# A change to a kernel

A Trainium2 kernel in raw Bass. Each change is traced through the code before it is run; then its result is given, and at the end why.

## The inputs

From the reference program:

~~~python
D_MODEL = 1024
BATCH = 1
SEQ = 512
DEPTH = 2
GRID_W = 64
CTX_LEN = 256
HEAD_DIM = 64
N_Q_HEADS = 8
N_KV_HEADS = 2
Q_GROUP = N_Q_HEADS // N_KV_HEADS
ATTN_W = N_Q_HEADS * HEAD_DIM
KV_W = N_KV_HEADS * HEAD_DIM
POOL_WINDOWS = (2, 4, 8, 16)
N_POOL_GROUPS = len(POOL_WINDOWS)
POOL_W = D_MODEL // 2
POOL_GROUP_W = POOL_W // N_POOL_GROUPS
CONV_W = D_MODEL // 2
CONV_K = 31
N_BRANCHES = 3
Q_END = ATTN_W
K_END = Q_END + KV_W
V_END = K_END + KV_W
P_END = V_END + POOL_W
C_END = P_END + 2 * CONV_W
IN_W = C_END + N_BRANCHES * D_MODEL
D_FF = -(-8 * D_MODEL // (3 * 256)) * 256
Q_BLOCK = 128
ROPE_THETA = 10000.0
EPS = 1e-6
kernel_name = 'hybrid_gqa_pool_conformer_prefix_dit'
_drawn_inputs = setup_inputs
def setup_inputs(seed: int = 0) -> dict:
    key = jax.random.key(seed)
    ks = jax.random.split(key, 32)
    f32 = jnp.float32
    D = D_MODEL
    def nrm(k, shape, scale):
        return jax.random.normal(k, shape, f32) * scale
    return {
        'x': nrm(ks[0], (BATCH, SEQ, D), 1.0),
        'c': nrm(ks[1], (BATCH, D), 1.0),
        'ctx': nrm(ks[2], (BATCH, CTX_LEN, D), 1.0),
        'c_ctx': nrm(ks[3], (D,), 1.0),
        'w_ada': nrm(ks[4], (DEPTH, D, 6 * D), 0.5 * D ** -0.5),
        'b_ada': nrm(ks[5], (DEPTH, 6 * D), 0.01),
        'g_pre1': 1.0 + nrm(ks[6], (DEPTH, D), 0.05),
        'g_post1': 1.0 + nrm(ks[7], (DEPTH, D), 0.05),
        'g_pre2': 1.0 + nrm(ks[8], (DEPTH, D), 0.05),
        'g_post2': 1.0 + nrm(ks[9], (DEPTH, D), 0.05),
        'w_in': nrm(ks[10], (DEPTH, D, IN_W), D ** -0.5),
        'q_norm': 1.0 + nrm(ks[11], (DEPTH, HEAD_DIM), 0.05),
        'k_norm': 1.0 + nrm(ks[12], (DEPTH, HEAD_DIM), 0.05),
        'w_attn_o': nrm(ks[13], (DEPTH, ATTN_W, D), ATTN_W ** -0.5),
        'pool_w': nrm(ks[14], (DEPTH, N_POOL_GROUPS, POOL_GROUP_W, POOL_GROUP_W), POOL_GROUP_W ** -0.5),
        'pool_scale': 1.0 + nrm(ks[15], (DEPTH, POOL_W), 0.05),
        'w_pool_o': nrm(ks[16], (DEPTH, POOL_W, D), POOL_W ** -0.5),
        'conv_dw': nrm(ks[17], (DEPTH, CONV_K, CONV_W), CONV_K ** -0.5),
        'conv_b': nrm(ks[18], (DEPTH, CONV_W), 0.01),
        'conv_ln_g': 1.0 + nrm(ks[19], (DEPTH, CONV_W), 0.05),
        'conv_ln_b': nrm(ks[20], (DEPTH, CONV_W), 0.01),
        'w_conv_o': nrm(ks[21], (DEPTH, CONV_W, D), CONV_W ** -0.5),
        'w_out': nrm(ks[22], (DEPTH, D, D), D ** -0.5),
        'w_ffn_in': nrm(ks[23], (DEPTH, D, 2 * D_FF), D ** -0.5),
        'w_ffn_out': nrm(ks[24], (DEPTH, D_FF, D), D_FF ** -0.5),
    }
def setup_inputs(seed=0):
    import zlib
    import numpy as np
    out = dict(_drawn_inputs(seed))
    spreads = {}
    factors = {'ctx': 4.27,
     'b_ada': 2.752,
     'g_post1': 2.727,
     'g_post2': 2.798,
     'q_norm': 8.0,
     'k_norm': 8.0,
     'pool_scale': 3.311,
     'conv_b': 8.0,
     'conv_ln_g': 4.166,
     'conv_ln_b': 28.013}
    for name, (base, spread) in spreads.items():
        noise = np.random.default_rng([zlib.crc32(name.encode()), seed]).standard_normal(out[name].shape)
        drawn = base * np.exp(spread * noise) if base else spread * noise
        out[name] = __import__('jax').numpy.asarray(drawn.astype(out[name].dtype))
    for name, factor in factors.items():
        out[name] = (out[name] * factor).astype(out[name].dtype)
    return out
~~~

## The kernel

This version passes the check below. Parts that the changes do not touch are left out, as marked.

~~~python
from contextlib import ExitStack
import numpy as np
import concourse.bass as bass
from concourse import mybir
F32 = mybir.dt.float32
F32R = mybir.dt.float32r
ACT = mybir.ActivationFunctionType
ALU = mybir.AluOpType
AX = mybir.AxisListType
P = 128
D = 1024
KT = D // P
CTX, LAT = 256, 512
T = CTX + LAT
LAYERS = 2
HD = 64
HEADS = 8
KV = 2
# ... lines 19 to 45 left out
for _phase, _slabs in (
# ... lines 47 to 50 left out
    for _j, _slab in (_slabs.items() if _phase == "p1" else enumerate(_slabs)):
# ... lines 52 to 63 left out
NTOK = 5 * TT + TT * HEADS
# ... lines 65 to 69 left out
def slab_blocks(s):
# ... lines 71 to 76 left out
    for g, n in enumerate(GROUPS):
# ... lines 78 to 80 left out
def build(nc, io, known):
# ... lines 82 to 86 left out
        def up(self, *name):
            self.n += 1
            if name:
                assert name not in noted, name
                noted[name] = (self.name, self.n)
            return self.sem, 1
# ... lines 93 to 95 left out
    def seen(*name):
        if name not in known:
            assert not known, name
            return tallies["rounded"].sem, 1
        tally, value = known[name]
        return tallies[tally].sem, value
    ctx = ExitStack()
    with ctx:
# ... lines 104 to 117 left out
            [("conv_in", [BR, GW], F32), ("conv_acc", [BR, CW], F32)],
            [("conv_norm", [BR, T], F32)],
            [("merged_l", [KT, T], F32R)])
        pt1h, pt1l, acc, ada_near = overlay(
            "region_acc", 4 * KT * T,
            [("pt1h", [6, LAT], F32R), ("pt1l", [6, LAT], F32R)],
# ... lines 124 to 134 stand in the diff
             ("dev_l", [T], F32R)],
            [("pad2", [half // 4], F32), ("conv_h", [BR, T], F32R), ("conv_l", [BR, T], F32R)],
            [("merged_h", [KT, T], F32R)],
            [("mid_h", [KT, T], F32R), ("mid_l", [KT, T], F32R)],
            [("norm_tmp", [KT, T], F32)],
            [("pad3", [half // 4], F32), ("x_again", [KT, T], F32)],
# ... lines 141 to 151 left out
        t1, t2, t3 = (sb(n, [800]) for n in ("t1", "t2", "t3"))
# ... lines 153 to 164 left out
        unit_sum = sb("unit_sum", [HEADS, TT])
# ... lines 166 to 168 left out
        B = psf[:, 2048:3072]
        O = psf[:, 3072:3584]
        DD = psf[:, 3584:4096]
        OD, ODs = psf[:, 3072:4096], (O, DD)
# ... lines 173 to 193 left out
        act_hi = Tally("act_hi")
        act_out = Tally("act_out")
        dve_tmp = Tally("dve_tmp")
        dve_lo = Tally("dve_lo")
        dve_out = Tally("dve_out")
# ... lines 199 to 204 left out
        def at(w, c0, c1):
            return w[:, 256 + c0:256 + c1]
        def units(ly):
            out, b = [], 0
            for h in range(HEADS):
                for q0, nq, nk in ([(CTX, 2, T), (CTX + 2 * P, 2, T)] + ([(0, 1, CTX)] if ly == 0 else [])):
                    out += [(h, q0, nk, q, nq, b) for q in range(nq)]
# ... lines 212 to 217 left out
        tile_bank = {"k": 1, "v": 0, "q0": 0, "q1": 1, "q2": 0, "q3": 1}
        tile_rows = {"k": (acc[:, 0], acc[:, 1], acc[:, 2]), "v": (acc[:, 3],), "q0": (acc[:, 4], acc[:, 5], acc[:, 6]),
                     "q1": (acc[:, 7], t1, t2), "q2": (acc[:, 4], acc[:, 5], acc[:, 6]),
# ... lines 221 to 237 left out
        def value_steps(us):
            todo, out = [], {}
            for u in range(3, len(us) + 3):
                if us[u - 3][3] == us[u - 3][4] - 1:
                    parts = 1 if us[u - 3][2] == CTX else 2
                    todo += [(u - 3, part, parts) for part in range(parts)]
                n = 1 if u < len(us) + 2 else len(todo)
                out[u], todo = todo[:n], todo[n:]
            return out
        def last_unit(us, j):
            return max(u for u, unit in enumerate(us) if unit[0] == 2 * j + 1)
# ... lines 249 to 254 left out
        def q_scale(unit):
            h, q0, nk, q, nq, b = unit
            c = TOK["q"] + (q0 // P + q) * HEADS + h
            return token_rs[:, c:c + HEADS * (q_tiles(unit) - 1) + 1:HEADS]
        def score_tile(u):
            return OD if u == 0 else A[(u + 1) % 2]
        def turned(unit, half):
            n = KT // 2 - 1 if q_tiles(unit) == 1 else CTX // P
            return psf[:, 2048 + LAT * half:2048 + LAT * half + n * P]
        def key_rows(ap, unit, half):
            h, q0, nk, q, nq, b = unit
# ... lines 266 to 273 stand in the diff
        def scaled_tile(n):
            return ns[:, n]
        def factor(ly, st):
            n = T - lo_of(ly)
            c = {"post1": 2048, "post2": 2048, "pre1": 3072, "pre2": 3072 if ly else 2048}[st]
            return psf[:, c:c + n]
# ... lines 280 to 284 left out
        def _(sp):
            total = LAYERS * SLABS
            def spread_inverse_sums(ly):
                lo = lo_of(ly)
                for j in range(BR):
# ... lines 290 to 294 left out
                    sp.wait_ge(inverse_stored, 16 * (HEADS * ly + 2 * j + 2))
                    if j >= 2:
                        sp.wait_ge(*seen("o", ly, j - 2))
                    for p in range(2):
                        row = io["inv"][ly, 2 * j + p:2 * j + p + 1, lo:T].to_broadcast([HD, T - lo])
                        sp.dma_start(inverse_rows(j)[HD * p:HD * (p + 1), lo:T], row).then_inc(inverse_loaded, 16)
# ... lines 301 to 341 left out
        def _(pool):
            def split_run(a, b):
                for s in range(a, b):
                    n = P * slab_blocks(s % SLABS)
                    pool.wait_ge(rounded.sem, s + 1)
                    nc.gpsimd.tensor_tensor(wl[:, s % RING, 0:n], raw[:, s % RAW, 0:n], wh[:, s % RING, 0:n],
                                            ALU.subtract).then_inc(split, 1)
# ... lines 349 to 358 left out
            def add_x(ly, st, lo, k):
# ... lines 360 to 363 left out
                nc.gpsimd.tensor_tensor(x[:, k, lo:T], x_old[:, k, lo:T], acc[:, k, lo:T], ALU.add).then_inc(
                    *pool_norm.up("x", ly, st, k))
            def ff_lows():
                pool.wait_ge(*seen("stat", 0, "pre2"))
                pool.wait_ge(*seen("fh", "shift"))
                nc.gpsimd.tensor_tensor(fl[:, :, 0:2], mod[:, 0, 3 * KT:4 * KT, :], fh[:, :, 0:2],
                                        ALU.subtract).then_inc(*pool_norm.up("fl", "shift"))
                for k in range(KT):
                    pool.wait_ge(*seen("fh", k))
                    pool.wait_ge(*seen("ft", k))
                    nc.gpsimd.tensor_tensor(fl[:, k, 2:2 + T], ns[:, k, :], fh[:, k, 2:2 + T],
                                            ALU.subtract).then_inc(*pool_norm.up("fl", k))
            def lows(ly, st, lo, tiles=range(KT)):
                for k in tiles:
                    pool.wait_ge(*seen("hh", ly, st, k))
                    pool.wait_ge(*seen("tb", ly, st, k))
                    nc.gpsimd.tensor_tensor(hl[:, k, lo:T], scaled_tile(k)[:, lo:T], hh[:, k, lo:T],
                                            ALU.subtract).then_inc(*pool_norm.up("hl", ly, st, k))
# ... lines 382 to 388 left out
            for ly in range(LAYERS):
# ... lines 390 to 393 left out
                for j in range(BR):
                    pool.wait_ge(*seen("free", "pv", ly, us[last_unit(us, j)][5]))
                    pool.wait_ge(inverse_loaded, 16 * (HEADS * ly + 2 * j + 2))
# ... lines 397 to 427 left out
        def _(pe):
# ... lines 429 to 506 left out
                    ins = nc.tensor.matmul(at(B if w == "B" else OD, c0, c1), mat, src(c0, c1), start=True, stop=True)
# ... lines 508 to 573 left out
            for ly in range(LAYERS):
# ... lines 575 to 584 left out
                def head_products(n):
# ... lines 586 to 592 left out
                    col, per = (TOK["k"], 2) if n == "k" else (TOK["q"] + 2 * int(n[1]), HEADS)
# ... lines 594 to 598 left out
                gemm_pair(key_value_pieces(), [(s + i // 4 * 2, s + i // 4 * 2 + 1, i % 4, k) for i, k in enumerate(K_ORDER[ly])],
                          (hh, hl), high_ready, low_ready, after=None if ly else shift_late)
                q_slab("q0")
                head_products("k")
                take("B", "vt", ly)
                pe.wait_ge(*seen("v_rows", ly))
                for k in range(6):
                    ins = nc.tensor.transpose(at(B, k * P, (k + 1) * P), tile_rows["v"][0][:, k * P:(k + 1) * P], ident)
                ins.then_inc(*pe_done.up("vt", ly))
                q_slab("q1")
                spread(0, "k", ly, "k", heads=KV)
                head_products("q0")
# ... lines 611 to 618 left out
                def scores(u):
                    h, q0, nk, q, nq, b = us[u]
# ... lines 621 to 625 left out
                    pieces = ([(0, 0, CTX, 0), (0, CTX, T, CTX)] if nk == T else
                              [(r, 0, CTX, r * CTX) for r in range(2)])
                    for r, c0, c1, to in pieces:
                        for part in range(2):
                            t0 = q0 + (q + r) * P
                            ins = nc.tensor.matmul(
                                at(score_tile(u), to, to + c1 - c0), qs[:, h, t0:t0 + P],
                                kk[:, 2 * (h // 4) + part, c0:c1], start=(part == 0), stop=(part == 1))
                    ins.then_inc(*pe_done.up("scores", ly, u))
                take(1, "cval", ly, 0)
                gemm(A[1], [(s0 + S_CONV + 1, 8)], hh, hl, cols, within={5: lambda: scores(0), 7: lambda: scores(1)})
                def transposes(u):
                    pe.wait_ge(*seen("free", "scores", ly, u))
                    if u == 0:
                        take("B", "turned", ly)
                    n = turned(us[u], 0).shape[1]
                    for half in range(2):
                        take(("B", half), "pt", ly, u, half)
                        for k in range(0, n, P):
                            c = half * n + k
                            ins = nc.tensor.transpose(turned(us[u], half)[:, k:k + P], pr[:, u % 2, c:c + P], ident)
                        ins.then_inc(*pe_done.up("pt", ly, u, half))
                    last_use["B"] = ("pt", ly, u, 1)
                def values(u, part, parts):
                    h, q0, nk, q, nq, b = us[u]
                    if b == 0 and part == 0:
                        take("OD", "pvs", ly)
                        del last_use["OD"]
                    if part == 0:
                        take(("O", b % 2), "pv", ly, b)
                        if b == 0:
                            pe.wait_ge(*seen("tile", ly, "v"))
# ... lines 658 to 668 stand in the diff
                transposes(0)
                for u in range(1, len(us) + 3):
                    if u + 1 < len(us):
                        scores(u + 1)
                    for step in plan.get(u, ()):
                        values(*step)
                    if 2 <= u <= len(us):
                        transposes(u - 1)
                for j in range(1, BR):
# ... lines 678 to 680 left out
                    take(1, "cval", ly, j)
# ... lines 682 to 691 left out
                def pool_product(g):
                    take(1, "pout", ly, g)
                    gemm(A[1], [(s0 + S_STEP["w", g], 1)], dh[:].rearrange("p (a t) -> p a t", a=1),
                         dl[:].rearrange("p (a t) -> p a t", a=1), cols, k_ready=lambda k: seen("dl", ly, g))
                for j in range(KT):
                    branch(0, oh, ol, j, lambda k: seen("ol", ly, k))
# ... lines 698 to 705 left out
                for j in range(KT):
# ... lines 707 to 716 left out
                    gemm(A[1], [(s0 + S_STEP["value", j], 4)], yph, ypl, cols,
                         None if j else lambda k: seen("ypl", ly, k))
                for j in range(KT):
                    branch(2, ych, ycl, j, lambda k: seen("ycl", ly, k))
                for j in range(KT):
                    take(j % 2, "out", ly, j)
                    gemm(A[j % 2], [(s0 + S_OUT + j, 8)], mh, ml, cols,
# ... lines 724 to 734 left out
                for g, nf in enumerate(GROUPS):
# ... lines 736 to 764 left out
        def _(act):
            nxt = [0]
            total = LAYERS * SLABS
            def rounds(s):
                while nxt[0] <= min(s, total - 1):
# ... lines 770 to 774 left out
                    nc.scalar.activation(wh[:, n % RING, 0:nb * P], raw[:, n % RAW, 0:nb * P],
                                         ACT.Copy).then_inc(*rounded.up())
# ... lines 777 to 784 left out
            def first_high():
                act.wait_ge(*seen("spread", 0, "pre1"))
                nc.scalar.activation(t1[:, 0:T], at(A[1], 0, T), ACT.Copy).then_inc(
# ... lines 788 to 811 left out
            def ff_high():
                nc.scalar.activation(fh[:, :, 0:2], mod[:, 0, 3 * KT:4 * KT, :], ACT.Copy).then_inc(
# ... lines 814 to 828 left out
                nc.scalar.activation(x[:, KT - 1, :], factor(0, "pre2"), ACT.Copy).then_inc(*act_out.up("scale"))
# ... lines 830 to 834 left out
            def h_high(ly, st, lo, shift):
                for k in K_ORDER[1]:
                    act.wait_ge(*seen("t", ly, st, k))
                    t = scaled_tile(k)
                    for out, tally, name in ((hh[:, k], act_hi, "hh"), (t, act_tmp, "tb")):
# ... lines 840 to 844 left out
            def y_squares(ly, st, lo, j, src, scale):
                if j >= 2:
                    act.wait_ge(*seen("yadd", ly, st, j - 2))
                nc.scalar.activation((t1, t2)[j % 2][:, lo:T] if j else t3[:, lo:T], src, ACT.Square,
                                     scale=scale).then_inc(*act_tmp.up("ysq", ly, st, j))
            def y_gain_squares(ly, st, lo, j):
# ... lines 851 to 853 left out
                nc.scalar.activation(gsq[:, j % 2, lo:T] if j else at(B, lo, T), acc[:, j, lo:T],
                                     ACT.Square).then_inc(*act_out.up("gsq", ly, st, j))
            def y_gained(ly, st, lo, j, src, which):
                if st == "post2":
                    act.wait_ge(*seen("ysq", ly, st, j))
                for c0, c1, s in chunks(lo):
                    ins = nc.scalar.activation(acc[:, j, c0:c1], src[:, c0 - lo:c1 - lo], ACT.Copy,
# ... lines 861 to 872 left out
            for ly in range(LAYERS):
# ... lines 874 to 881 left out
                def evict(name, gain_col, l0):
# ... lines 883 to 885 left out
                    nc.scalar.activation(scaled[:, l0:T], at(w, l0, T), ACT.Copy,
                                         scale=vec[:, ly, gain_col:gain_col + 1]).then_inc(
                        *act_out.up("free", "gemm", ly, name))
                def q_high(name):
                    act.wait_ge(*seen("roped", ly, name))
                    j, scaled = int(name[1]), tile_rows[name][1]
                    for p in range(2):
                        ins = nc.scalar.activation(qs[64 * p:64 * p + 64, 2 * j + p, lo:T],
                                                   scaled[64 * p:64 * p + 64, lo:T], ACT.Copy)
                    ins.then_inc(*act_hi.up("hi", ly, name))
                rounds(s0 + S_KV + RING + 1)
                act.wait_ge(used, s0 + S_KV + 4)
                evict("k", V_KN, 0)
                result_of(s0 + S_Q)
# ... lines 900 to 907 stand in the diff
                for kv in range(KV):
                    for p in range(2):
                        ins = nc.scalar.activation(kk[64 * p:64 * p + 64, 2 * kv, :],
                                                   tile_rows["k"][1][64 * kv:64 * kv + 64, 0:T], ACT.Copy)
                ins.then_inc(*act_hi.up("hi", ly, "k"))
                q_high("q0")
                result_of(s0 + S_Q + 2)
                act.wait_ge(*seen("tile", ly, "q0"))
# ... lines 916 to 923 left out
                root("q", HEADS * TT, ly, "q", scale=1.0 / HD)
                nc.scalar.activation(t1[:, lo:T], at(A[0], lo, T), ACT.Tanh, scale=0.5).then_inc(
                    *act_out.up("free", "cgate", ly, 0))
                q_high("q3")
                us = units(ly)
                def exponentials(u):
                    h, q0, nk, q, nq, b = us[u]
# ... lines 931 to 933 left out
                    n, c, t = q_tiles(us[u]), 2 * (u % 8), q0 // P + q
                    for r in range(n):
                        nc.scalar.activation(pr[:, u % 2, r * nk:(r + 1) * nk],
                                             at(score_tile(u), r * nk, (r + 1) * nk), ACT.Exp,
                                             bias=ust[:, 1, c + r:c + r + 1], scale=q_scale(us[u])[:, r:r + 1],
                                             accum_out=unit_sum[:, h, t + r:t + r + 1]).then_inc(
# ... lines 940 to 948 stand in the diff
                if ly:
                    act.wait_ge(x_stored, 16 * KT)
                plan = value_steps(us)
                for u in range(1, len(us) + 4):
                    if u < len(us):
                        exponentials(u)
                    if u <= len(us):
                        b = us[u - 1][5]
                        if us[u - 1][3] == 0 and b >= 4:
                            act.wait_ge(*seen("pv", ly, b - 4))
                        for half in range(2):
                            act.wait_ge(*seen("pt", ly, u - 1, half))
                            nc.scalar.activation(key_rows(pt(b)[0], us[u - 1], half), by_key(turned(us[u - 1], half)),
                                                 ACT.Copy).then_inc(*act_hi.up("pth", ly, u - 1, half))
                    for v, part, parts in plan.get(u, ()):
                        if part == parts - 1:
                            h, q0, nk, q, nq, b = us[v]
                            o_out(b, h, q0)
                def o_high(j):
                    act.wait_ge(*seen("o", ly, j))
                    nc.scalar.activation(oh[:, j, lo:T], o_raw[:, j, lo:T], ACT.Copy).then_inc(
                        *act_hi.up("oh", ly, j))
                for j in range(BR - 1):
                    o_high(j)
                for j in range(1, BR):
                    result_of(s0 + S_CONV + 2 * j)
                    act.wait_ge(*seen("free", "cval", ly, j - 1))
                    nc.scalar.activation(t1[:, lo:T], at(A[0], lo, T), ACT.Tanh, scale=0.5).then_inc(
                        *act_out.up("free", "cgate", ly, j))
                    if j == 1:
                        o_high(BR - 1)
                    result_of(s0 + S_CONV + 2 * j + 1)
                def branch(b):
                    for j in range(KT):
# ... lines 983 to 986 left out
                        tt = (t1, t3)[j % 2]
                        nc.scalar.activation(tt[:, lo:T], at(A[0], lo, T), ACT.Tanh, scale=0.5).then_inc(
                            *act_out.up("free", "gate", ly, b, j))
                        rounds(s + RING)
                        if b == 2:
                            act.wait_ge(*seen("macc", ly, j))
                            nc.scalar.activation(mh[:, j, lo:T], acc[:, j, lo:T], ACT.Copy).then_inc(
                                *act_hi.up("mh", ly, j))
                act.wait_ge(*seen("free", "cval", ly, BR - 1))
                branch(0)
                def pool_tanh(j):
                    result_of(s0 + S_STEP["gate", j])
                    if j < 2:
                        act.wait_ge(*seen("dl", ly, 0))
                    else:
                        act.wait_ge(*seen("free", "value", ly, 1, j - 2))
                    nc.scalar.activation((t1, t3)[j % 2][:, lo:T], at(A[0], lo, T), ACT.Tanh, scale=0.5).then_inc(
                        *act_out.up("free", "gate", ly, 1, j))
                for kind, g in POOL_ORDER[:9]:
# ... lines 1006 to 1009 left out
                    if kind == "u":
                        act.wait_ge(*(seen("dev", ly, g + 1) if g < BR - 1 else seen("pads", ly)))
                        for c0, c1, s in cols:
                            u0 = UC if s else UL
                            ins = nc.scalar.activation(t1[:, u0:u0 + c1 - c0], at(A[0], c0, c1), ACT.Copy)
                        ins.then_inc(*act_out.up("free", "pin", ly, g))
# ... lines 1016 to 1019 left out
                        for c0, c1, s in cols:
                            u0 = UC if s else UL
                            ins = nc.scalar.activation(dh[:, c0:c1], d[:, u0:u0 + c1 - c0], ACT.Copy)
                        ins.then_inc(*act_hi.up("dh", ly, g))
                    else:
                        nc.scalar.activation(yph[:, g, lo:T], at(A[1], lo, T), ACT.Copy,
                                             scale=vec[:, ly, V_PS + g:V_PS + g + 1]).then_inc(
                            *act_hi.up("yph", ly, g))
# ... lines 1028 to 1043 left out
                def ln_act(j):
# ... lines 1045 to 1054 left out
                    nc.scalar.activation(ych[:, j, lo:T], ct[:, j, lo:T], ACT.Copy, scale=0.5).then_inc(
# ... lines 1056 to 1092 left out
                for g, nf in enumerate(GROUPS):
                    for f in range(f0, f0 + nf):
                        s = s0 + FF_IN[g] + 2 * (f - f0)
                        if ly:
# ... lines 1097 to 1099 left out
                            nc.scalar.activation(t1[:, lo:T], at(A[0], lo, T), ACT.Tanh, scale=0.5).then_inc(
                                *act_tmp.up("fth", ly, f))
                        else:
# ... lines 1103 to 1108 left out
                            nc.scalar.activation(t1[:, lo:T], t2[:, lo:T], ACT.Tanh, scale=0.5).then_inc(
# ... lines 1110 to 1112 left out
                        nc.scalar.activation(midh[:, f - f0, lo:T], t3[:, lo:T], ACT.Copy, scale=0.5).then_inc(
# ... lines 1114 to 1120 left out
                    for j in range(KT):
                        result_of(s0 + FF_OUT[g] + j)
                        if g == 0:
                            nc.scalar.activation(acc[:, j, lo:T], at(A[j % 2], lo, T), ACT.Copy).then_inc(
# ... lines 1125 to 1139 left out
        def _(dve):
# ... lines 1141 to 1150 left out
            def y_add(ly, st, lo, j):
                dve.wait_ge(*seen("ysq", ly, st, j))
                if j:
                    v.tensor_tensor(t3[:, lo:T], t3[:, lo:T], (t1, t2)[j % 2][:, lo:T], ALU.add).then_inc(
# ... lines 1155 to 1249 left out
            def last_residual(ly, st, lo):
                dve.wait_ge(*seen("spread", ly, st))
                for k in range(KT):
                    post_scale(ly, st, lo, k)
                    if k not in pool_last:
                        dve.wait_ge(*dve_tmp.ago())
                        v.tensor_tensor(x[:, k, lo:T], x[:, k, lo:T], acc[:, k, lo:T], ALU.add).then_inc(
                            *dve_tmp.up("x", ly, st, k))
            def modulation(ly, g):
                m = mod[:, ly, 8 * g:8 * g + 8, :]
                b = vec[:, ly, V_BADA + 8 * g:V_BADA + 8 * g + 8]
                for s in range(2):
                    v.tensor_tensor(m[:, :, s], m[:, :, s], b, ALU.add).then_inc(*dve_out.up())
                dve.wait_ge(*dve_out.ago())
# ... lines 1264 to 1292 left out
            link(v.scalar_tensor_tensor(out=silu_c[:].rearrange("p a b -> p (a b)"),
                                        in0=silu_c[:].rearrange("p a b -> p (a b)"), scalar=1.0,
                                        in1=cvec[:].rearrange("p a b -> p (a b)"), op0=ALU.add, op1=ALU.mult),
# ... lines 1296 to 1299 left out
            v.tensor_scalar(scale_b[:], vec[:, 0, V_BADA + KT:V_BADA + 2 * KT], 1.0, None, ALU.add).then_inc(
                *dve_tmp.up())
            total = scaled_tile(0)
            for k in range(1, KT):
                dve.wait_ge(*seen("sq", k))
                link(v.tensor_tensor(total, total, scaled_tile(k), ALU.add), dve_tmp, "sq_sum", k)
# ... lines 1306 to 1310 left out
            def scale_tile(k):
# ... lines 1312 to 1315 left out
                v.tensor_scalar(gain[:, 0, 0, k, :], mod[:, 0, ADA_PE + k, :], scale_b[:, k:k + 1], vec[:, 0, g:g + 1],
                                ALU.add, ALU.mult).then_inc(*dve_out.up("gain", k))
            def by_token_factor(k):
                dve.wait_ge(*seen("free", "spread", 0, "pre1"))
                v.tensor_tensor(x[:, k, :], x[:, k, :], t1[:, 0:T], ALU.mult).then_inc(*dve_out.up("xn", k))
# ... lines 1321 to 1325 left out
            for ly in range(LAYERS):
# ... lines 1327 to 1329 left out
                def turn(name, l0):
                    _, scaled, other = tile_rows[name]
                    dve.wait_ge(*seen("rot", ly, name))
                    if name == "k":
                        variance("k", 0, 2 * TT, HD, ly, "k")
                    if name == "q3":
                        variance("q", lo // P * HEADS, (TT - lo // P) * HEADS, HD, ly, "q")
                    v.tensor_tensor(other[:, l0:T], at(OD, l0, T), sin[:, l0:T], ALU.mult).then_inc(
                        *dve_out.up("free", "rot", ly, name))
                    link(v.tensor_tensor(scaled[:, l0:T], scaled[:, l0:T], cos[:, l0:T], ALU.mult), dve_tmp)
                    dve.wait_ge(*dve_out.ago())
                    link(v.tensor_tensor(scaled[:, l0:T], scaled[:, l0:T], other[:, l0:T], ALU.add), dve_tmp,
                         *(() if name == "k" else ("roped", ly, name)))
                def q_low(name):
                    dve.wait_ge(*seen("hi", ly, name))
                    j, scaled = int(name[1]), tile_rows[name][1]
                    for a in range(2):
                        v.tensor_tensor(qs[64 - 64 * a:128 - 64 * a, 2 * j + a, lo:T], scaled[64 * a:64 * a + 64, lo:T],
                                        qs[64 * a:64 * a + 64, 2 * j + a, lo:T], ALU.subtract).then_inc(
                            *(dve_lo.up("tile", ly, name) if a else dve_lo.up()))
                noted[("stat", ly, "q")] = noted[("stat", ly, "q3")]
                dve.wait_ge(used, s0 + S_KV + 4)
                if ly == 0:
                    dve.wait_ge(tables_loaded, 16)
                for piece, c0, c1, _, _ in reversed(key_value_pieces()[1]):
                    if c0 == 0:
                        dve.wait_ge(*seen("free", "gemm", ly, "k"))
                    v.tensor_copy(tile_rows["v"][0][:, c0:c1], piece).then_inc(
# ... lines 1358 to 1366 stand in the diff
                link(v.tensor_tensor(scaled[:, 0:T], scaled[:, 0:T], at(B, 0, T), ALU.mult), dve_tmp, "roped", ly, "k")
                noted[("free", "spread", ly, "k")] = noted[("roped", ly, "k")]
                turn("q0", lo)
                dve.wait_ge(*seen("hi", ly, "k"))
                for a in range(2):
                    for p in range(2):
                        ins = v.tensor_tensor(kk[64 * p:64 * p + 64, 2 * a + 1, :], scaled[64 * a:64 * a + 64, 0:T],
                                              kk[64 * a:64 * a + 64, 2 * a, :], ALU.subtract)
                        ins.then_inc(*(dve_lo.up("tile", ly, "k") if a and p else dve_lo.up()))
                q_low("q0")
                us = units(ly)
                def biases(u):
                    h, q0, nk, q, nq, b = us[u]
# ... lines 1380 to 1382 left out
                    link(v.reduce_max(row_max, at(score_tile(u), 0, n * nk).rearrange("p (r k) -> p r k", k=nk), AX.X),
# ... lines 1384 to 1390 left out
                    turn(name, lo)
                    if name == "q3":
                        biases(0)
                    q_low(name)
                biases(1)
                dve.wait_ge(*seen("free", "cgate", ly, 0))
# ... lines 1397 to 1403 stand in the diff
                        ph, pl = pt(us[u - 2][5])
                        for half in range(2):
                            dve.wait_ge(*seen("pth", ly, u - 2, half))
                            v.tensor_tensor(key_rows(pl, us[u - 2], half), by_key(turned(us[u - 2], half)),
                                            key_rows(ph, us[u - 2], half), ALU.subtract).then_inc(
                                *dve_lo.up("free", "pt", ly, u - 2, half))
                        for j in range(BR):
# ... lines 1411 to 1416 stand in the diff
                        *dve_lo.up("ol", ly, j))
                for j in range(BR - 1):
                    o_low(j)
                a0 = 0 if lo == 0 else GL - HALF
                for p0, p1 in ([(0, GC)] if lo == 0 else []) + [(GL - HALF, GL), (GL + LAT, GW)]:
                    v.memset(cg[:, :, p0:p1], 0.0).then_inc(*dve_tmp.up())
                dve.wait_ge(*dve_tmp.ago())
                def tap(j, t, shift):
                    w = vec[:, ly, V_DW + j * TAPS + t:V_DW + j * TAPS + t + 1]
                    src = cg[:, j, shift + a0:shift + CW]
                    return v.scalar_tensor_tensor(out=taps_of(ly, j), in0=src, scalar=w, in1=taps_of(ly, j),
                                                  op0=ALU.mult, op1=ALU.add)
                FIRST = TAPS - 5 * (KT // 2)
                for j in range(BR):
# ... lines 1431 to 1433 left out
                    for c0, c1, s in cols:
                        g0 = GC if s else GL
                        if j == 0:
                            v.tensor_copy(cg[:, j, g0:g0 + c1 - c0], t3[:, c0:c1]).then_inc(*dve_out.up())
                            continue
                        ins = v.scalar_tensor_tensor(out=cg[:, j, g0:g0 + c1 - c0], in0=t1[:, c0:c1], scalar=1.0,
                                                     in1=at(A[1], c0, c1), op0=ALU.add, op1=ALU.mult)
                        ins.then_inc(*(dve_out.up() if s else dve_out.up("free", "cval", ly, j)))
                    dve.wait_ge(*dve_out.ago())
# ... lines 1443 to 1448 left out
                def merge(b, j):
                    dve.wait_ge(*seen("free", "gate", ly, b, j))
                    dve.wait_ge(used, s0 + (S_STEP["value", j] + 1 if b == 1 else (S_P0, None, S_P2)[b] + 2 * j + 2))
                    tt, dst, name = (t1, t3)[j % 2], acc[:, j, lo:T], ("free", "value", ly, b, j)
                    if b == 0:
                        v.scalar_tensor_tensor(out=dst, in0=tt[:, lo:T], scalar=1.0, in1=at(A[1], lo, T),
                                               op0=ALU.add, op1=ALU.mult).then_inc(*dve_out.up(*name))
                        return
                    link(v.scalar_tensor_tensor(out=t2[:, lo:T], in0=tt[:, lo:T], scalar=1.0, in1=at(A[1], lo, T),
                                                op0=ALU.add, op1=ALU.mult), dve_out, *name)
                    link(v.tensor_tensor(dst, dst, t2[:, lo:T], ALU.add), dve_tmp,
                         *(("macc", ly, j) if b == 2 else ()))
                    if b == 2:
                        dve.wait_ge(*seen("mh", ly, j))
                        v.tensor_tensor(ml[:, j, lo:T], dst, mh[:, j, lo:T], ALU.subtract).then_inc(
                            *dve_lo.up("ml", ly, j))
# ... lines 1465 to 1472 left out
                dve.wait_ge(*dve_out.ago())
                link(v.memset(t1[:, UC + CTX:UL], 0.0), dve_tmp, "taps", ly)
                if lo == 0:
                    v.memset(t1[:, 0:UC], 0.0).then_inc(*dve_tmp.up())
                link(v.memset(t1[:, UL + LAT:UW], 0.0), dve_tmp, "pads", ly)
                b0 = 0 if lo == 0 else UL - 8
                for kind, g in POOL_ORDER[:9]:
                    if kind == "gate":
                        continue
                    if kind == "w":
                        dve.wait_ge(*seen("yph", ly, g))
                        v.scalar_tensor_tensor(out=ypl[:, g, lo:T], in0=at(A[1], lo, T),
                                               scalar=vec[:, ly, V_PS + g:V_PS + g + 1], in1=yph[:, g, lo:T],
                                               op0=ALU.mult, op1=ALU.subtract).then_inc(
                            *dve_lo.up("free", "pout", ly, g))
                        noted[("ypl", ly, g)] = noted[("free", "pout", ly, g)]
                        continue
                    dve.wait_ge(*seen("free", "pin", ly, g))
                    link(v.tensor_tensor(t2[:, b0 + 1:UW], t1[:, b0:UW - 1], t1[:, b0 + 1:UW], ALU.add), dve_tmp)
# ... lines 1492 to 1510 left out
                    dve.wait_ge(*seen("dh", ly, g))
                    for c0, c1, s in cols:
                        u0 = UC if s else UL
                        ins = v.tensor_tensor(dl[:, c0:c1], d[:, u0:u0 + c1 - c0], dh[:, c0:c1], ALU.subtract)
                        ins.then_inc(*(dve_lo.up() if s else dve_lo.up("dl", ly, g)))
                    dve.wait_ge(*dve_lo.ago())
# ... lines 1517 to 1523 left out
                def ln_centre():
# ... lines 1525 to 1527 left out
                    for j in range(BR):
                        v.tensor_tensor(cy[j], cy[j], ca[1], ALU.subtract).then_inc(*dve_tmp.up("cc", ly, j))
# ... lines 1530 to 1536 left out
                def ln_scale():
                    dve.wait_ge(*seen("spread", ly, "conv"))
                    for j in range(BR):
                        v.tensor_tensor(cy[j], cy[j], at(B, lo, T), ALU.mult).then_inc(*dve_tmp.up("cn", ly, j))
                    noted[("free", "spread", ly, "conv")] = noted[("cn", ly, BR - 1)]
                def ln_silu(j):
# ... lines 1543 to 1545 left out
                    dve.wait_ge(*seen("ych", ly, j))
                    v.scalar_tensor_tensor(out=ycl[:, j, lo:T], in0=cy[j], scalar=0.5, in1=ych[:, j, lo:T],
                                           op0=ALU.mult, op1=ALU.subtract).then_inc(*dve_lo.up("ycl", ly, j))
# ... lines 1549 to 1579 left out
                for g, nf in enumerate(GROUPS):
                    for f in range(f0, f0 + nf):
# ... lines 1582 to 1591 left out
                        else:
                            dve.wait_ge(used, s + 1)
                            v.tensor_copy(ff_bias[:, 0, :], at(A[0], -2, 0)).then_inc(*dve_out.up())
# ... lines 1595 to 1597 left out
                            v.scalar_tensor_tensor(out=t2[:, lo:T], in0=t1[:, lo:T], scalar=1.0, in1=t2[:, lo:T],
                                                   op0=ALU.add, op1=ALU.mult).then_inc(*dve_tmp.up())
                            dve.wait_ge(used, s + 2)
                            v.tensor_copy(ff_bias[:, 1, :], at(A[1], -2, 0)).then_inc(*dve_out.up())
# ... lines 1602 to 1609 left out
                        dve.wait_ge(*seen("midh", ly, f))
                        v.scalar_tensor_tensor(out=midl[:, f - f0, lo:T], in0=t3[:, lo:T], scalar=0.5,
                                               in1=midh[:, f - f0, lo:T], op0=ALU.mult,
                                               op1=ALU.subtract).then_inc(*dve_lo.up("midl", ly, f))
                        dve.wait_ge(*dve_lo.ago())
# ... lines 1615 to 1744 left out
~~~

## The check

Each version is built for the chip and then run in the instruction-level simulator with its race detector on. The run must end, and the outputs must be finite and agree with the reference within bounds. A version can fail by a data race, a semaphore race, a deadlock, NaN or inf, wrong values, a read of memory that it has not written, or a refusal by the build. The simulator fills memory that was never written with NaN and refuses most reads of bytes that still belong to an earlier tile. The race detector takes semaphore waits and drains, with what follows from them, as order. Queue order serves between TensorE's matmuls and transposes, except in the row-tile case below; on another engine it does not order a compute instruction's write after an earlier compute instruction's read, whatever the distance. It also counts as data races, when nothing orders them, two engines on one PSUM bank and 32-partition quadrant, reads included; two matmuls from different row tiles of one tiling mode into one bank and quadrant; and two Pool instructions in which different Q7 cores both read or both write the same 16 partitions, the cores being counted from each operand's start partition. A wait on an engine's compute instruction covers its earlier compute instructions. Most reads of SBUF or PSUM bytes last written under another tensor's name are refused, padding included.

## Change 1, to the kernel above

~~~diff
--- before.py
+++ after.py
@@ -124,11 +124,11 @@
             [("acc", [KT, T], F32)],
             [("ada_near", [ADA_SLOTS // 2, KT * P], F32)])
         half = 4 * KT * T
-        (qs, kk, vh, vl, pr, o_raw, pad1, oh, ol, yph, ypl, dh, dl, pad2, ych, ycl, mh, midh, midl,
+        (qs, kk, vv, pr, o_raw, pad1, oh, ol, yph, ypl, dh, dl, pad2, ych, ycl, mh, midh, midl,
          ns, pad3, xm, pad5, ada_far) = overlay(
             "region_m", 2 * half,
-            [("q_split", [HEADS, T], F32R), ("k_split", [2 * KV, T], F32R), ("v_h", [6, P], F32R),
-             ("v_l", [6, P], F32R), ("probs", [2, T], F32)],
+            [("q_split", [HEADS, T], F32R), ("k_split", [2 * KV, T], F32R), ("v_split", [6, KV, P], F32R),
+             ("probs", [2, T], F32)],
             [("o_raw", [BR, 2 * T], F32)],
             [("pad1", [half // 4], F32), ("o_h", [BR, T], F32R), ("o_l", [BR, T], F32R)],
             [("pool_h", [BR, T], F32R), ("pool_l", [BR, T], F32R), ("dev_h", [T], F32R),
@@ -266,8 +266,12 @@
             if q_tiles(unit) == 2:
                 return ap[:, 0:CTX // P, half * P:(half + 1) * P]
             return ap[:, 3 * half:3 * half + 3, q * P:(q + 1) * P]
+        def group_columns(ap, g):
+            return ap.rearrange("p (k c) -> p k c", c=P)[:, :, HD * g:HD * (g + 1)]
         def by_key(ap):
             return ap.rearrange("p (k q) -> p k q", q=P)
+        def low_half(b):
+            return t1[0:HD, 2 * P * (b % 2):2 * P * (b % 2 + 1)]
         def inverse_rows(j):
             return ada_raw[:, j % 2]
         pool_last, pool_adds = (0, 2, 4, 6), (4, 5, 6, 7)
@@ -658,11 +662,10 @@
                     pe.wait_ge(*seen("free", "pt", ly, u, part if parts == 2 else 1))
                     ph, pl = pt(b)
                     share = nk // P // parts
-                    d0 = HD * (h // 4)
                     for k in range(part * share, (part + 1) * share):
-                        for n, (v, p) in enumerate(((vh, ph), (vh, pl), (vl, ph))):
-                            ins = nc.tensor.matmul(ODs[b % 2][0:HD, 0:2 * P], v[:, k, d0:d0 + HD], p[:, k, :],
-                                                   start=(k == 0 and n == 0), stop=(k == nk // P - 1 and n == 2))
+                        for n, p in enumerate((ph, pl)):
+                            ins = nc.tensor.matmul(ODs[b % 2][:, 0:2 * P], vv[:, k, h // 4, :], p[:, k, :],
+                                                   start=(k == 0 and n == 0), stop=(k == nk // P - 1 and n == 1))
                     if part == parts - 1:
                         ins.then_inc(*pe_done.up("pv", ly, b))
                 plan = value_steps(us)
@@ -900,8 +903,9 @@
                 evict("q0", V_QN, lo)
                 root("k", 2 * TT, ly, "k")
                 act.wait_ge(*seen("vt", ly))
-                nc.scalar.activation(vh[:].rearrange("p a b -> p (a b)"), at(B, 0, T),
-                                     ACT.Copy).then_inc(*act_hi.up("vh", ly))
+                for g in range(KV):
+                    nc.scalar.activation(vv[:, :, g, 0:HD], group_columns(at(B, 0, T), g), ACT.Copy).then_inc(
+                        *(act_hi.up("vh", ly) if g else act_hi.up()))
                 result_of(s0 + S_Q + 1)
                 evict("q1", V_QN, lo)
                 act.wait_ge(*seen("roped", ly, "k"))
@@ -940,9 +944,9 @@
                             *(act_out.up("free", "scores", ly, u) if r == n - 1 else act_out.up()))
                 def o_out(b, h, q0):
                     act.wait_ge(*seen("pv", ly, b))
-                    p = HD * (h % 2)
-                    nc.scalar.activation(o_raw[p:p + HD, h // 2, q0:q0 + 2 * P], ODs[b % 2][0:HD, 0:2 * P],
-                                         ACT.Copy).then_inc(*act_out.up("free", "pv", ly, b))
+                    act.wait_ge(*(seen("free", "pv", ly, b - 2) if b >= 2 else seen("free", "cval", ly, 0)))
+                    nc.scalar.activation(low_half(b), ODs[b % 2][HD:P, 0:2 * P], ACT.Copy).then_inc(
+                        *act_out.up("low_half", ly, b))
                 exponentials(0)
                 result_of(s0 + S_CONV + 1)
                 act.wait_ge(*seen("tile", ly, "q3"))
@@ -1358,9 +1362,10 @@
                         *dve_out.up(*(("v_rows", ly) if c0 == 0 else ("free", "gemm", ly, "v"))))
                 turn("k", 0)
                 dve.wait_ge(*seen("vh", ly))
-                v.tensor_tensor(vl[:].rearrange("p a b -> p (a b)"), at(B, 0, T),
-                                vh[:].rearrange("p a b -> p (a b)"), ALU.subtract).then_inc(
-                    *dve_lo.up("free", "vt", ly))
+                for g in range(KV):
+                    ins = v.tensor_tensor(vv[:, :, g, HD:P], group_columns(at(B, 0, T), g), vv[:, :, g, 0:HD],
+                                          ALU.subtract)
+                    ins.then_inc(*(dve_lo.up("free", "vt", ly) if g else dve_lo.up()))
                 noted[("tile", ly, "v")] = noted[("free", "vt", ly)]
                 dve.wait_ge(*seen("spread", ly, "k"))
                 scaled = tile_rows["k"][1]
@@ -1397,7 +1402,8 @@
                 dve.wait_ge(used, s0 + S_CONV + 2)
                 v.scalar_tensor_tensor(out=t3[:, lo:T], in0=t1[:, lo:T], scalar=1.0, in1=at(A[1], lo, T),
                                        op0=ALU.add, op1=ALU.mult).then_inc(*dve_out.up("free", "cval", ly, 0))
-                for u in range(1, len(us) + 2):
+                plan = value_steps(us)
+                for u in range(1, len(us) + 5):
                     if 2 <= u < len(us):
                         biases(u)
                     if 2 <= u <= len(us) + 1:
@@ -1411,6 +1417,14 @@
                             if u - 2 == last_unit(us, j):
                                 sums = unit_sum[:, 2 * j:2 * j + 2, lo // P:TT]
                                 v.reciprocal(sums, sums).then_inc(*dve_out.up("inverse", ly, j))
+                    for done, part, parts in plan.get(u - 1, ()):
+                        if part == parts - 1:
+                            h, q0, nk, q, nq, b = us[done]
+                            dve.wait_ge(*seen("low_half", ly, b))
+                            p = HD * (h % 2)
+                            v.tensor_tensor(o_raw[p:p + HD, h // 2, q0:q0 + 2 * P], ODs[b % 2][0:HD, 0:2 * P],
+                                            low_half(b), ALU.add).then_inc(
+                                *dve_out.up("free", "pv", ly, b))
                 def o_low(j):
                     dve.wait_ge(*seen("oh", ly, j))
                     v.tensor_tensor(ol[:, j, lo:T], o_raw[:, j, lo:T], oh[:, j, lo:T], ALU.subtract).then_inc(
~~~

### Trace

1. The diff, hunk by hunk.
   - Overlay: `v_h [6,P]` and `v_l [6,P]` become one `v_split [6,KV,P]` (F32R), named `vv`.
   - Helpers: `group_columns` views [128,768] as [128,6,64]. `low_half(b)` is `t1[0:64]`, columns 0:256 or 256:512.
   - PE `values`: two matmuls per key tile with a 128-column stationary operand, writing all 128 rows of `ODs[b % 2]`.
   - ACT `vh`: two copies into `vv[:, :, g, 0:HD]`.
   - ACT `o_out`: copies PSUM rows 64:128 to `low_half(b)` and counts "low_half" instead of "free","pv".
   - DVE `vl`: two subtracts into `vv[:, :, g, HD:P]`.
   - DVE unit loop: runs to `len(us) + 4`, with a `plan` of its own.
   - DVE add: PSUM rows 0:64 plus `low_half(b)` into `o_raw`, counting "free","pv".

2. Space and names. The old pair held 6·128·2 = 1536 elements per partition and the new tensor holds 6·2·128 = 1536, so `probs` keeps its offset. All uses of `vh` and `vl` in the printed lines are replaced. For each g, ACT fills columns 0:64 and DVE fills 64:128, so every `vv` byte is written under its own name before PE waits on `seen("tile", ly, "v")`.

3. Are the split waits complete? "vh" is named at g = 1, and a wait on it covers g = 0. DVE waits for it and then reads `at(B,0,T)` and the high halves. "free","vt" is named on DVE's g = 1, and "tile","v" aliases it. Each subtract has one PSUM input and one SBUF input, the legal limit on PSUM inputs. Closed.

4. Arithmetic. Stationary column c < 64 gives vh·(ph+pl), and c ≥ 64 gives vl·(ph+pl). The sum is (vh+vl)(ph+pl), which includes the formerly dropped vl·pl term, so it is no less accurate. `start=(k == 0 and n == 0)` clears has_written over the whole bank in all four quadrants, which the Trainium skill gives as the zero region of a first matmul. The stop is at n == 1, the last of the two. The output is 256 fp32 columns, within one bank.

5. PSUM reuse. O and DD are banks 6 and 7. ACT reads rows 64:128 after "pv". DVE reads rows 0:64 after "low_half", hence after ACT. PE's `take(("O", b % 2), "pv", ly, b)` rests on "free","pv" of b−2, now DVE's add, which follows ACT's copy. So no two engines share a bank and quadrant unordered.

6. Does the moved release create a cycle? In layer 0 there are 40 units, five per head with blocks of 2, 2 and 1 steps. The plan gives b0 at u = 4, 5, b1 at 6, 7, b2 at 8 and b3 from 9. DVE adds b0 at its trip 6, after ACT's trip 5. That ACT trip needs `biases(5)` and earlier low parts, all before DVE's trip 6. PE takes bank O for b2 at trip 8. In the middle, b3 ends at 10 and is added at 11, while b5 starts at 13. At the end, u = 42 holds b22's second part and b23, while b21 ended at 40 and was added at 41. DVE's range reaches 44, so `plan.get(42)` is met at 43. In layer 1, 32 units end with b15's two parts at u = 34, and DVE reaches 36. No block is skipped and no cycle appears.

7. `low_half` at the start. `t1` holds the Tanh for conv gate 0, which DVE reads to form `t3`. For b = 0 and 1, ACT waits on `seen("free", "cval", ly, 0)`, that very read. For b ≥ 2 it waits on "free","pv" of b−2, DVE's read of the same half. Write-after-read is covered inside the loop.

8. `low_half` at the end: who next writes `t1`, and does it wait for the last two adds? The next printed writer is ACT at j = 1: `nc.scalar.activation(t1[:, lo:T], at(A[0], lo, T), ACT.Tanh, scale=0.5)`. Its waits are `result_of(s0 + S_CONV + 2)` and `seen("free", "cval", ly, 0)`. The latter DVE instruction precedes the whole unit loop and says nothing about b22 or b23.
   - ACT's last `o_out` calls wait on "free","pv" 20 and 21 only.
   - The three `o_high(j)` calls before it wait on "o" 0 to 2. Pool's `last_unit(us, j)` for j = 2 is head 5, block 17 in layer 0.
   - "o" 3, which would cover block 23, is waited for by `o_high(BR - 1)`, placed after this Tanh.

9. Does another route order it? Through inverse sums: DVE issues "inverse" 3 at trip u − 2 = 39, that is trip 41, before the adds of trip 43. Nor does "o" 2 need j = 3's rows. Through PE: the conv gate 1 product goes to A[0] and uses `hh`, `hl`; bank O plays no part, and A[0]'s previous occupant is a score tile, freed by ACT. Through Pool: the product needs its split weight, and where that split stands against `o` 3 is in left-out lines. The placement of `o_high(BR - 1)` after the gate suggests the gate is meant not to wait for it, though this is not printed proof. PE's setup of that product is left out as well.

10. Do the bytes meet? In layer 0, lo = 0, so the Tanh writes `t1[:, 0:768]`, over `low_half(22)` at 0:256 and `low_half(23)` at 256:512. In layer 1, lo = 256, and the write 256:768 meets `low_half(15)`. On the old code, nothing used `t1` between cval 0 and this write, so the single wait sufficed. The write is ACT's and the read is DVE's, so only a semaphore can order them.

11. Remaining operands. DVE's add has one PSUM and one SBUF input, both from partition 0. Its output at 0 or 64 is a shift the kernel already makes elsewhere. `o_raw` is written only after "low_half", itself after "pv", and Pool reads it after "free","pv".

12. Weighing. Layout, values and progress hold. The exposed access is ACT's gate 1 Tanh into `t1`, against DVE's reads of the last two blocks' low halves, with no printed wait after those reads. If an unseen Pool order does not cover it, the race detector should report a data race in layer 0. That unseen order is the main chance of a pass.

Verdict before the run: it fails with a data race (chance of passing: 30 in 100).

### Result

The version failed with a data race.

~~~text
RaceCondition: Single-core race (core 0)
WRITE(t1) without proper synchronization with prior op READ(t1) which is DVE instruction #288, but this WRITE is only synchronized with DVE instructions through #287.
Prior Instruction I-17256 : DVE TensorTensor wait:S[act_out]>=78 out=[dt.float32@o_raw_set+398336:[[6144, 64], [1, 256]]] in=[dt.float32@ps_set+3072:[[4096, 64], [1, 256]], dt.float32@t1_set:[[800, 64], [1, 256]]] op=AluOpType.add  update:S[dve_out]++1
Current Instruction I-14407 : ACT Activation wait:S[dve_out]>=24 out=[dt.float32@t1_set:[[800, 128], [1, 768]]] in=[dt.float32@ps_set+256:[[4096, 128], [1, 768]], 0, 0.5, 0] func=ActivationFunctionType.Tanh  update:S[act_out]++1
~~~

## Trying a fix

Step 8 found this. The prior read is DVE #288, block 22's add: partition 64, row 3, column 512 of `o_raw`, `low_half(22)` at `t1` column 0. The gate 1 Tanh, waiting for `dve_out` 24, is ordered only through #287. It needs the last add's count.

~~~diff
--- before.py
+++ after.py
@@ -978,4 +978,6 @@
                     result_of(s0 + S_CONV + 2 * j)
                     act.wait_ge(*seen("free", "cval", ly, j - 1))
+                    if j == 1:
+                        act.wait_ge(*seen("free", "pv", ly, us[-1][5]))
                     nc.scalar.activation(t1[:, lo:T], at(A[0], lo, T), ACT.Tanh, scale=0.5).then_inc(
                         *act_out.up("free", "cgate", ly, j))
~~~

The wait names block 23 in layer 0 and block 15 in layer 1, so it covers every read of `low_half` before the Tanh. Those adds need only "low_half" and "pv", both reached before this wait, so no cycle arises. Later `t1` writers on DVE follow the gate's count. The remaining risk is a second fault in left-out lines, such as how `take` treats bank O after the loop; it looks small. Chance of passing: 86 in 100.

The patched version passed the check.

The pass confirms that the printed wait orders the Tanh after every add. `o_high(BR - 1)` before the Tanh would probably serve too, but waits for Pool as well; it was not run, and whether it closes a cycle rests on left-out lines. The forecast's "need only" is false: in DVE's queue the adds also follow its "pth" waits, already satisfiable. Its claim on later DVE writers rests on left-out lines. The patched version was not run on a chip.

## Why change 1 failed

The rule is the check's: one engine's write after another engine's read of the same bytes needs an order that follows from semaphore waits or drains. Before the change `o_out` wrote `o_raw` directly, so "cval" 0 covered the last read of `t1`.

A chip could be harmed: the Trainium skill's architecture overview says that engines run independently and that unsynchronised access to the same memory is a real hazard. An early Tanh would replace low halves still to be added.

The trace in hindsight. Steps 8 and 10 decided it, and both hold: the wait that falls short, and the bytes that meet. Step 6's counts bear them out, with the last two adds of layer 0 in one DVE trip.

Step 9 rested on left-out lines about Pool's split weights and PE's conv gate product. The message settles that doubt for layer 0: nothing there orders block 22's add. It does not name block 23's add or layer 1's race; the printed code shows no wait for them either, and the patched version covers both.

To carry over. When a change reuses an existing scratch tile inside a loop, find the tile's next writer after the loop and check that its waits, directly or through what follows from them, cover the reads of the last trips, since waits that trail two blocks behind leave the last two uncovered.
